# A change to a kernel

A Trainium2 kernel in raw Bass. Each change is traced through the code before it is run; then its result is given, and at the end why.

## The inputs

From the reference program:

~~~python
D_MODEL = 1024
BATCH = 1
SEQ = 512
DEPTH = 2
CTX_LEN = 256
GRID_W = 64
N_BRANCH = 4
BRANCH_W = D_MODEL // N_BRANCH
MLA_HEADS = 4
MLA_NOPE = 64
MLA_ROPE = 32
MLA_V = 64
MLA_Q_LORA = 256
MLA_KV_LORA = 128
ML_HEADS = 4
ML_DH = 64
ML_CONV = 3
ML_CHUNK = 64
GLA_HEADS = 4
GLA_DK = 32
GLA_DV = 64
GLA_RANK = 16
GLA_TAU = 16.0
GLA_CHUNK = 64
DIFF_HEADS = 4
DIFF_DQK = 32
DIFF_DV = 64
ROPE_DIM = 32
ROPE_BASE = 10000.0
Q_BLOCK = 128
N_EXPERTS = 16
EC_CAPACITY = 2
EXPERT_FF = 1408
NEG_BIG = -1e30
EPS = 1e-6
MLA_COLS = (MLA_Q_LORA, MLA_KV_LORA, MLA_ROPE)
ML_COLS = (2 * ML_HEADS * ML_DH, ML_HEADS * ML_DH, ML_HEADS * ML_DH, 2 * ML_HEADS, 2 * ML_HEADS)
GLA_COLS = (GLA_HEADS * GLA_DK, GLA_HEADS * GLA_DK, GLA_HEADS * GLA_DV, GLA_HEADS * GLA_DV, 2 * GLA_RANK)
DIFF_COLS = (DIFF_HEADS * 2 * DIFF_DQK, DIFF_HEADS * 2 * DIFF_DQK, DIFF_HEADS * DIFF_DV)
MIXER_COLS = (sum(MLA_COLS), sum(ML_COLS), sum(GLA_COLS), sum(DIFF_COLS))
N_IN = sum(MIXER_COLS)
~~~

The reference program's inputs, by name, type and shape:

~~~text
x: float32 [1, 512, 1024]
c: float32 [1, 1024]
ctx: float32 [1, 256, 1024]
c_ctx: float32 [1024]
w_ada: float32 [2, 1024, 6144]
b_ada: float32 [2, 6144]
g_mix_pre: float32 [2, 1024]
g_mix_post: float32 [2, 1024]
g_ffn_pre: float32 [2, 1024]
g_ffn_post: float32 [2, 1024]
w_in: float32 [2, 1024, 3024]
g_q_lat: float32 [2, 256]
w_uq: float32 [2, 256, 384]
g_kv_lat: float32 [2, 128]
w_ukv: float32 [2, 128, 512]
w_conv: float32 [2, 3, 512]
b_conv: float32 [2, 512]
b_igate: float32 [2, 2, 4]
b_fgate: float32 [2, 2, 4]
g_mlstm_out: float32 [2, 256]
w_alpha2: float32 [2, 2, 16, 128]
b_alpha: float32 [2, 2, 128]
g_gla_out: float32 [2, 256]
diff_lambda: float32 [2, 4, 32]
g_diff_out: float32 [2, 256]
w_branch: float32 [2, 4, 256, 1024]
w_gate: float32 [2, 1024, 4096]
b_gate: float32 [2, 4096]
w_out: float32 [2, 1024, 1024]
w_router: float32 [2, 1024, 16]
w_e_gate: float32 [2, 16, 1024, 1408]
w_e_up: float32 [2, 16, 1024, 1408]
w_e_down: float32 [2, 16, 1408, 1024]
~~~

## The kernel

This version passes the check below. Parts that the changes do not touch are left out, as marked.

~~~python
import math
from contextlib import ExitStack
import numpy as np
import concourse.bass as bass
from concourse import mybir
F32 = mybir.dt.float32
ALU = mybir.AluOpType
AF = mybir.ActivationFunctionType
AX = mybir.AxisListType
P = 128
D = 1024
KD = D // P
CTX, LAT = 256, 512
T = CTX + LAT
NT = T // P
CT = CTX // P
DEPTH = 2
# ... lines 18 to 28 left out
ADA_FIRST = 4
# ... lines 30 to 34 left out
PIECE = {(0, f"ada{_q}"): _q for _q in range(ADA_FIRST)}
N_IN, N_EXP = [ADA_FIRST], []
for _L in range(DEPTH):
    for _i, _name in enumerate(layer_pieces(_L)):
        PIECE[_L, _name] = N_IN[_L] + _i
    N_EXP.append(N_IN[_L] + len(layer_pieces(_L)))
    N_IN.append(N_EXP[_L] + PIECES_EXP * NE)
W_IN_SPLIT = (456, 512, 512, 304, 512, 512, 256)
# ... lines 43 to 89 left out
        self.eng, self.sems, self.own = eng, sems, own
# ... lines 91 to 100 left out
    def nth(self, name, by=1):
        return self.value(name, by)
# ... lines 103 to 108 left out
def hybrid_layers(nc, I, out, stop=None):
    ctx = ExitStack()
    with ctx:
        def sb(name, cols):
            return ctx.enter_context(nc.sbuf_tensor(name, [P, cols], F32))
        X = sb("X", NT * D)[:, :].rearrange("p (t d) -> p t d", t=NT)
# ... lines 115 to 121 left out
        work = sb("work", WORK_W)
# ... lines 123 to 130 left out
        f_rows = [nc.dram_tensor(f"f_rows{L}", (T - first_row[L], D), F32, kind="Internal").ap() for L in range(DEPTH)]
        x_rows = nc.dram_tensor("x_rows", (LAT, D), F32, kind="Internal").ap()
# ... lines 133 to 138 left out
        def pk(name):
            s, w = PK[name]
            return packs[:, s:s + w]
        ident, ones = cc("ident"), cc("ones")
# ... lines 143 to 151 left out
        sems = {n: ctx.enter_context(nc.semaphore(n)) for n in names}
# ... lines 153 to 166 left out
        EXP_DOWN = (4, 4, 3)
        def slot(n, w=512, k=KD):
            s = (n % SLOTS) * SLOT
            return ring[:, s:s + k * w].rearrange("p (k n) -> p k n", k=k)
# ... lines 171 to 176 left out
        marks = {}
# ... lines 178 to 186 left out
        def segs(L, queries=False):
# ... lines 188 to 227 left out
        a_ql = area(0, 2 * T).rearrange("p (i t) -> p i t", i=2)
        a_kv = area(2 * T, T)
        a_sq = area(3 * T, 3 * T).rearrange("p (i t) -> p i t", i=3)
        a_krf = area(6 * T, T)
# ... lines 232 to 258 left out
        gI, gF = area(13504, T), area(13504 + T, T)
        g_q, g_k = area(0, T), area(T, T)
# ... lines 261 to 286 left out
        o_x = area(8 * D, NT * D).rearrange("p (t d) -> p t d", t=NT)
        e_xn = area(0, NT * D).rearrange("p (t d) -> p t d", t=NT)
        e_junk = area(6 * D, 1024)
# ... lines 290 to 294 left out
        xr = X.rearrange("p t d -> p (t d)")
        e_affT, e_wk, e_mk, e_cu = (xr[:, i * T:(i + 1) * T] for i in range(4))
        e_sel = xr[:, 0:NT * CAPS].rearrange("p (t j) -> p t j", t=NT)
        e_ta = xr[:, NT * CAPS:NT * (CAPS + 2)].rearrange("p (t c) -> p t c", t=NT)
        e_rows = xr[:, NT * (CAPS + 2):NT * (CAPS + 2) + D]
        e_hid = xr[:, 4 * T:4 * T + FF]
        e_sg = xr[:, 4 * T + FF:4 * T + FF + 1024].rearrange("p (b n) -> p b n", b=2)
# ... lines 302 to 307 stand in the diff
        s_A = small[:, 128:160].rearrange("p (s j k) -> p s j k", s=2, j=2)
        s_G = small[:, 160:192].rearrange("p (s j k) -> p s j k", s=2, j=2)
        s_B = small[:, 192:224].rearrange("p (s j k) -> p s j k", s=2, j=2)
# ... lines 311 to 313 left out
        s_r = small[:, 242:248]
# ... lines 315 to 338 left out
        def _(pe):
# ... lines 340 to 351 left out
            def all_free(kind):
                pe.wait_ge(sems[kind + "_free"], st[kind])
# ... lines 354 to 356 left out
            def stir(kind, n):
                start, of = rings[kind][-1]
                if st[kind] - start >= len(of):
                    pe.wait_ge(sems[kind + "_free"], st[kind] - len(of) + 1)
                stir_bank(ring_bank(kind, st[kind]), n)
            def used(n, kind="a"):
                piece_done[n] = (kind + "_done", st[kind])
            def fm(w, c0, M, off, n):
                b = job("a")
                for k in range(KD):
                    ins = pe.matmul(b[0:M, 0:n], w[:, k, c0:c0 + M], HT[:, k, off:off + n], start=(k == 0), stop=(k == KD - 1))
                ins.then_inc(sems["a_done"], 1)
            def tm(w, c0, n, t):
# ... lines 370 to 372 left out
                ins.then_inc(sems["a_done"], 1)
            def transpose_tiles(kind, src, tiles, rows=P):
                b = job(kind)
                for i, t in enumerate(tiles):
                    ins = pe.transpose(b[0:rows, i * P:(i + 1) * P], src(t), ident)
# ... lines 378 to 380 left out
            def norm_transposes(L, xn):
                pe.wait_ge(sems["xn"], c.nth("xn", 1))
                for k in range(KD):
                    for off, n in SEG:
                        transpose_tiles("a", lambda t: xn[:, t, k * P:(k + 1) * P], seg_tiles(off, n))
                ring("a", (0, 1, 2))
            def turn_tile(t, xn):
                pe.wait_ge(sems["xn"], c.nth("xn"))
# ... lines 389 to 395 stand in the diff
                pe.wait_ge(w_in[n % SLOTS], landings(n))
            def ada_rows(q):
                n = PIECE[0, f"ada{q}"]
                weights(n)
                b = job("a")
                w = slot(n)
# ... lines 402 to 404 left out
                ins.then_inc(sems["a_done"], 1)
                used(n)
            def ada_turn(q):
# ... lines 408 to 412 left out
                ins.then_inc(sems["a_done"], 1)
            def merge_units(L, count):
                for _ in range(count):
# ... lines 416 to 420 left out
                    if d4 == 0 and off == chunks(L)[0]:
                        if half == 0:
                            pe.wait_ge(sems["branch_done"], 4 * L + n_ + 1)
                        weights(n)
                        pe.wait_ge(sems[f"wbr{m % 2}"], 16 * (4 * L + m // 2 + 1))
                    w = slot(n)
# ... lines 427 to 433 left out
                    if d4 == 3 and off == chunks(L)[-1]:
                        used(n, "g")
            def finish_transposes(y):
                pe.wait_ge(sems["y_ready"], c.nth("y_ready"))
# ... lines 438 to 452 stand in the diff
                        for i in rows:
                            ins = pe.matmul(b[:, t:t + 1], a_sq[:, i, t * P:(t + 1) * P], ones[:, 0:1],
                                            start=(i == rows[0]), stop=(i == rows[-1]))
# ... lines 456 to 464 stand in the diff
                def queries(t):
                    b = job("d")
                    for i in range(2):
                        ins = pe.matmul(b[:, 0:384], a_ql[:, i, t * P:(t + 1) * P], uq[:, i, :], start=(i == 0), stop=(i == 1))
                    ins.then_inc(sems["d_done"], 1)
                first = [t for t in QT if t >= CT]
# ... lines 471 to 473 left out
                for t in range(NT):
                    ins = pe.transpose(b[:, t * 32:(t + 1) * 32], a_krf[0:32, t * P:(t + 1) * P], ident[0:32, 0:32])
                ins.then_inc(sems["d_done"], 1)
                for t in first[1:] + [t for t in QT if t < CT]:
                    queries(t)
                for t in range(NT):
                    b = job("a")
                    pe.matmul(b[:, :], a_kv[:, t * P:(t + 1) * P], pk("w_ukv"), start=True, stop=True).then_inc(sems["a_done"], 1)
# ... lines 482 to 500 left out
            def attention(L, items, maps, q, k, p, PT, v):
# ... lines 502 to 520 left out
                def weigh(i, it):
                    pe.wait_ge(sems["d_free"], marks["T", L, maps, it])
# ... lines 523 to 559 left out
            def mlstm(L):
                n0 = PIECE[L, "ml0"]
# ... lines 562 to 591 left out
                for h in range(4):
                    products(h, 0)
                    for j in range(NT):
# ... lines 595 to 603 left out
                        for d in range(2):
                            ts = ml_tiles(L, d, j)
# ... lines 606 to 614 left out
            def gla(L):
                n0 = PIECE[L, "gl0"]
# ... lines 617 to 633 left out
                for d in range(2):
                    for off, n in SEG:
                        b = job("a")
                        pe.matmul(b[:, 0:n], wa[0:16, d, :], g_a[0:16, d, off:off + n], start=True, stop=True).then_inc(sems["a_done"], 1)
# ... lines 638 to 679 left out
            def diff(L):
                n0 = PIECE[L, "df0"]
# ... lines 682 to 710 left out
            def merge(L):
# ... lines 712 to 721 left out
                def project(t):
                    for half in range(2):
# ... lines 724 to 727 left out
                        ins.then_inc(sems["a_done"], 1)
                def route(t):
                    pe.wait_ge(sems["a_free"], marks["turned", t][0])
                    pe.wait_ge(sems["t_free"], marks["turned", t][1])
# ... lines 732 to 737 left out
                weights(PIECE[L, "wo0"])
                weights(PIECE[L, "wo1"])
                for i, t in enumerate(QT):
                    project(t)
                    if i == len(QT) - 1:
                        used(PIECE[L, "wo0"])
                        used(PIECE[L, "wo1"])
# ... lines 745 to 755 stand in the diff
                for j in range(len(QS)):
                    pe.wait_ge(sems["diag"], c.nth("diag"))
                    for half in range(2):
                        b = job("a")
                        for k in range(4):
                            ins = pe.matmul(b[:, k * P:(k + 1) * P], ones, diag[:, j, half * 4 + k, :], start=True, stop=True)
                        ins.then_inc(sems["a_done"], 1)
            def moe(L):
                pe.wait_ge(sems["aff"], c.nth("aff"))
                for off, n in QS:
                    b = job("d")
                    for i, t in enumerate(seg_tiles(off, n)):
                        ins = pe.transpose(b[0:NE, i * P:(i + 1) * P], e_aff[:, t, :], ident)
                    ins.then_inc(sems["d_done"], 1)
                stir("a", 64 if len(QS) == 2 else 44)
# ... lines 771 to 776 left out
                pe.wait_ge(sems["a_free"], st["a"])
                pe.wait_ge(sems["d_free"], st["d"])
                pe.wait_ge(sems["t_free"], st["t"])
                cap = CAPS if len(QS) == 2 else CAP_L
                two = cap == 64
                n0 = N_EXP[L]
# ... lines 783 to 798 left out
                def expert(e, last):
# ... lines 800 to 829 left out
                    def down(i):
# ... lines 831 to 833 left out
                        kk = EXP_DOWN[i]
# ... lines 835 to 883 left out
            for L in range(DEPTH):
                SEG, QS, QT = segs(L), segs(L, True), qtiles(L)
                pe.wait_ge(sems["pack_in"], 16 * (L + 1))
                if L == 0:
# ... lines 888 to 893 left out
                    norm_transposes(L, e_xn)
                mla(L)
                mlstm(L)
                gla(L)
                diff(L)
                merge(L)
# ... lines 900 to 910 stand in the diff
        def _(act):
            c = Order(act, sems, "act_order")
            st = {"unit": 0}
            def do(*a, **kw):
                c.seq(act.activation(*a, **kw))
            def copy(dst, src):
                c.seq(act.activation(dst, src, AF.Copy))
            def bank():
                return ring_bank("a", c.n["a_done"] - 1)
            def ada_rows(q):
                act.wait_ge(sems["a_done"], c.nth("a_done"))
                b = bank()
                copy(s_mrow[:, q % 2, :], b[:, :])
                act.sem_inc(sems["a_free"], 1)
                act.sem_inc(sems["mrow"], 1)
            def ada_turn(q):
                act.wait_ge(sems["a_done"], c.nth("a_done"))
# ... lines 928 to 930 left out
                act.sem_inc(sems["a_free"], 1)
# ... lines 932 to 943 left out
            def square(src, t, junk):
                do(junk, src, AF.Square, accum_out=s_ssq[:, t:t + 1])
            def tile_root(t):
                root("ms", s_rt[:, t:t + 1], s_ms[:, t:t + 1], "rt")
            def evict_tile(t, s):
                j = 0 if t >= CT else 1
                act.wait_ge(sems["a_done"], c.nth("a_done"))
                b = bank()
                for k in range(4):
                    do(HT[:, k, t * P:(t + 1) * P], b[:, k * P:(k + 1) * P], AF.Identity,
                       scale=s_A[:, s, j, k:k + 1], bias=s_B[:, s, j, k:k + 1])
                act.sem_inc(sems["a_free"], 1)
            def root(need, dst, src, ready):
                act.wait_ge(sems[need], c.nth(need))
                do(dst, src, AF.Sqrt)
                act.sem_inc(sems[ready], 1)
            def norm_mod(L, s):
                for k in range(KD):
                    for off, n in SEG:
                        act.wait_ge(sems["a_done"], c.nth("a_done"))
                        b = bank()
                        j = 0 if off else 1
                        do(HT[:, k, off:off + n], b[:, 0:n], AF.Identity, scale=s_A[:, s, j, k:k + 1], bias=s_B[:, s, j, k:k + 1])
                        act.sem_inc(sems["a_free"], 1)
            def softplus_parts(dst, src, need, ready):
                act.wait_ge(sems[need], c.nth(need))
                do(dst, src, AF.Abs)
# ... lines 971 to 1004 stand in the diff
                for t in range(NT):
                    act.wait_ge(sems["a_done"], c.nth("a_done"))
                    b = bank()[:, :].rearrange("p (h c) -> p h c", h=4)
                    do(a_ktm[:, t, :, 0:64], b[:, :, 0:64], AF.Copy, scale=s_lat[:, 1, t:t + 1])
                    do(a_v[:, t, :, :], b[:, :, 64:128], AF.Copy, scale=s_lat[:, 1, t:t + 1])
                    act.sem_inc(sems["a_free"], 1)
                act.sem_inc(sems["mla_kv"], 1)
                for h in range(4):
                    for off, n in QS:
                        act.wait_ge(sems["a_done"], c.nth("a_done"))
                        b = bank()
                        copy(a_qT[0:96, h, off:off + n], b[0:96, 0:n])
                        act.sem_inc(sems["a_free"], 1)
                    for off, n in SEG:
                        act.wait_ge(sems["a_done"], c.nth("a_done"))
                        b = bank()
                        copy(a_kT[0:96, h, off:off + n], b[0:96, 0:n])
                        act.sem_inc(sems["a_free"], 1)
                softmax(L, [(h, t) for h in range(4) for t in QT], 1, lambda b, m: a_P[:, b, :], 96 ** -0.5)
                finish(L)
            def softmax(L, items, maps, p, scale):
                for i, it in enumerate(items):
                    if maps == 1 and L == 0 and i >= 3:
                        ada_step(i - 3)
                    if i >= 2:
                        act.wait_ge(sems["d_done"], marks[("T", L, maps, items[i - 2])])
# ... lines 1031 to 1050 left out
            def mlstm(L):
                for i in range(4):
                    for off, n in (QS if i < 2 else SEG):
                        act.wait_ge(sems["a_done"], c.nth("a_done"))
# ... lines 1055 to 1057 left out
                        act.sem_inc(sems["a_free"], 1)
                act.sem_inc(sems["ml_raw"], 1)
                for t in range(NT):
                    act.wait_ge(sems["a_done"], c.nth("a_done"))
# ... lines 1062 to 1065 left out
                    act.sem_inc(sems["a_free"], 1)
# ... lines 1067 to 1094 left out
            def gla(L):
                for off, n in SEG:
                    act.wait_ge(sems["a_done"], c.nth("a_done"))
# ... lines 1098 to 1100 left out
                    act.sem_inc(sems["a_free"], 1)
                for off, n in QS:
                    act.wait_ge(sems["a_done"], c.nth("a_done"))
                    b = bank()
                    copy(g_q[:, off:off + n], b[:, 0:n])
                    act.sem_inc(sems["a_free"], 1)
                for off, n in SEG:
                    act.wait_ge(sems["a_done"], c.nth("a_done"))
                    b = bank()
                    copy(g_k[:, off:off + n], b[:, 0:n])
                    act.sem_inc(sems["a_free"], 1)
                for t in range(NT):
                    act.wait_ge(sems["a_done"], c.nth("a_done"))
# ... lines 1114 to 1117 left out
                    act.sem_inc(sems["a_free"], 1)
                for d in range(2):
                    for off, n in SEG:
                        act.wait_ge(sems["a_done"], c.nth("a_done"))
                        b = bank()
                        do(g_lg[:, d, off:off + n], b[:, 0:n], AF.Identity, bias=pk("b_alpha")[:, d:d + 1])
                        act.sem_inc(sems["a_free"], 1)
# ... lines 1125 to 1142 left out
            def diff(L):
# ... lines 1144 to 1146 left out
                for t in range(NT):
                    act.wait_ge(sems["a_done"], c.nth("a_done"))
                    b = bank()
                    copy(d_tm[:, t, :], b[:, :])
                    act.sem_inc(sems["a_free"], 1)
                for t in range(NT):
                    act.wait_ge(sems["a_done"], c.nth("a_done"))
                    b = bank()
                    copy(d_v[:, t, :, :], b[:, 0:256].rearrange("p (h c) -> p h c", h=4))
                    act.sem_inc(sems["a_free"], 1)
                act.sem_inc(sems["mla_tm"], 1)
                gates(L, DF_GAP)
                for i in range(2):
                    for off, n in QS:
                        act.wait_ge(sems["a_done"], c.nth("a_done"))
                        b = bank()
                        copy(d_q[:, i, off:off + n], b[:, 0:n])
                        act.sem_inc(sems["a_free"], 1)
                    for off, n in SEG:
                        act.wait_ge(sems["a_done"], c.nth("a_done"))
                        b = bank()
                        copy(d_k[:, i, off:off + n], b[:, 0:n])
                        act.sem_inc(sems["a_free"], 1)
                softmax(L, [(h, t) for h in range(4) for t in QT], 2, lambda b, m: d_P[:, b, m, :], 32 ** -0.5)
                finish(L, DF_END)
            def merge(L):
# ... lines 1173 to 1176 left out
                for x, t in enumerate(QT):
                    for half in range(2):
                        act.wait_ge(sems["a_done"], c.nth("a_done"))
# ... lines 1180 to 1182 left out
                        act.sem_inc(sems["a_free"], 1)
# ... lines 1184 to 1187 left out
                    act.wait_ge(sems["x_new"], c.nth("x_new"))
# ... lines 1189 to 1192 left out
            def rows(row):
                for j in range(len(QS)):
                    for half in range(2):
                        act.wait_ge(sems["a_done"], c.nth("a_done"))
                        b = bank()
                        copy(row[:, j, half * 512:half * 512 + 512], b[:, :])
                        act.sem_inc(sems["a_free"], 1)
                    act.sem_inc(sems["grow"], 1)
            def moe(L):
# ... lines 1202 to 1215 left out
                def turned(g):
# ... lines 1217 to 1220 left out
                def expert():
                    hidden(0)
                    hidden(1)
                    if cap == 64:
                        turned(0)
                    hidden(2)
                    if cap == 64:
                        turned(1)
                        turned(2)
                    act.wait_ge(sems["idx_now"], c.nth("idx_now"))
                    act.wait_ge(sems["ys"], c.nth("ys", 3))
                    do(e_ys[0:cap, 0:512], banks[6][0:cap, :], AF.Copy, scale=s_sel[0:cap, 1:2])
# ... lines 1233 to 1235 left out
                with act.Fori(0, NE) as e:
                    c.begin(e, per)
                    expert()
                    c.e = None
# ... lines 1240 to 1260 stand in the diff
                SEG, QS, QT = segs(L), segs(L, True), qtiles(L)
                act.wait_ge(sems["pack_in"], 16 * (L + 1))
                if L == 0:
                    act.wait_ge(sems["sc_zero"], 1)
                    do(s_sc[:, :, 0:2], s_cs, AF.Silu)
                    act.sem_inc(sems["silc"], 1)
                    for t in range(NT):
                        square(X[:, t, :], t, V_N["junk"])
# ... lines 1269 to 1271 left out
                        ada_rows(q)
                        if q > 0:
                            ada_turn(q - 1)
                    ada_turn(ADA_FIRST - 1)
                    act.wait_ge(sems["amod"], 1)
                    norm_mod(L, 0)
                else:
                    act.wait_ge(sems["x_saved"], 16 * (LAT // P))
                mla(L)
                mlstm(L)
                gla(L)
                diff(L)
                merge(L)
                moe(L)
        @block.vector
        def _(dve):
# ... lines 1288 to 1290 left out
            def bank():
                return ring_bank("d", c.n["d_done"] - 1)
            def tt(o_, a, b, op):
                S(dve.tensor_tensor(o_, a, b, op))
            def ts(o_, a, s1, op0, s2=None, op1=None):
                if op1 is None:
                    S(dve.tensor_scalar(o_, a, s1, None, op0))
                else:
                    S(dve.tensor_scalar(o_, a, s1, s2, op0, op1))
            def copy(o_, a):
                S(dve.tensor_copy(o_, a))
# ... lines 1302 to 1305 left out
            def norm_all(xn, src):
                dve.wait_ge(sems["ssq"], c.nth("ssq"))
                ts(s_ms, s_ssq, 1.0 / D, ALU.mult, EPS, ALU.add)
                dve.sem_inc(sems["ms"], 1)
                dve.wait_ge(sems["rt"], c.nth("rt"))
                S(dve.reciprocal(s_r, s_rt))
                for t in range(NT):
                    ts(xn[:, t, :], src[:, t, :], s_r[:, t:t + 1], ALU.mult)
                dve.sem_inc(sems["xn"], 1)
            def factor(t):
                ts(s_ms[:, t:t + 1], s_ssq[:, t:t + 1], 1.0 / D, ALU.mult, EPS, ALU.add)
# ... lines 1317 to 1326 stand in the diff
                n = c.nth("t_done")
                dve.wait_ge(sems["t_done"], n)
                h = HT[:, 4:KD, t * P:(t + 1) * P]
                tt(h, ring_bank("t", n - 1)[:, :].rearrange("p (k c) -> p k c", k=4),
                   s_A[:, s, j, 4:KD].unsqueeze(2).to_broadcast([P, 4, P]), ALU.mult)
                tt(h, h, s_B[:, s, j, 4:KD].unsqueeze(2).to_broadcast([P, 4, P]), ALU.add)
                dve.sem_inc(sems["t_free"], 1)
            def diagonals(s, diag):
                for i, (off, n) in enumerate(QS):
                    for k in range(KD):
                        ts(diag[:, i, k, :], ident, s_G[:, s, 0 if off else 1, k:k + 1], ALU.mult)
                    dve.sem_inc(sems["diag"], 1)
            def residual(t, y, row):
                i = 0 if t >= CT else 1
                stt(y[:, t, :], y[:, t, :], s_r[:, t:t + 1], row[:, i, :], ALU.mult, ALU.mult)
                tt(o_x[:, t, :], o_x[:, t, :], y[:, t, :], ALU.add)
                dve.sem_inc(sems["x_new"], 1)
# ... lines 1344 to 1388 left out
            def attention(L, items, maps, p, PT, y, scale):
# ... lines 1390 to 1405 left out
                def turned(i, it):
# ... lines 1407 to 1442 left out
            def head_norm(y, sc):
                t0 = QT[0]
# ... lines 1445 to 1503 left out
            def mlstm(L):
# ... lines 1505 to 1549 left out
                for h in range(4):
# ... lines 1551 to 1570 left out
                    t0, nq = QT[0], len(QT)
# ... lines 1572 to 1667 left out
            def diff(L):
# ... lines 1669 to 1684 left out
                finish(L, 3, d_y, pk("g_diff"), 1.0 - lam0, DF_END)
            def merge(L):
# ... lines 1687 to 1690 left out
                dve.wait_ge(sems["grow"], c.nth("grow", len(QS)))
                dve.wait_ge(sems["x_back"], 16 * (2 + L))
                for i, t in enumerate(QT):
                    dve.wait_ge(sems["yo"], c.nth("yo"))
                    tt(s_ssq[:, t:t + 1], s_ssq2[:, 0, t:t + 1], s_ssq2[:, 1, t:t + 1], ALU.add)
                    factor(t)
# ... lines 1697 to 1703 stand in the diff
                dve.wait_ge(sems["d_done"], c.nth("d_done"))
                b = bank()
                lg = b[:, t0 * NE:NT * NE].rearrange("p (t e) -> p t e", t=nq)
                S(dve.tensor_reduce(s_soft[:, 0, 0:nq], lg, AX.X, ALU.max))
                a = e_aff[:, t0:NT, :]
# ... lines 1709 to 1716 left out
                for off, n in QS:
                    dve.wait_ge(sems["d_done"], c.nth("d_done"))
                    b = bank()
# ... lines 1720 to 1745 left out
            def moe(L):
                route(L)
                t0, nq = QT[0], len(QT)
# ... lines 1749 to 1814 left out
                per = {"silu": 3, "gu": 6, "chosen": 1, "rows_t": 1, "ys": 3, "put": 1,
                       "dve_order": 2 + len(QS) + 2 + 3 + (cap == 64) + 3 * len(QS) + 1 + 2}
# ... lines 1817 to 1823 left out
                n, more = len(QT), L + 1 < DEPTH
                if more:
                    dve.wait_ge(sems["pack_in"], 16 * (L + 2))
                    ts(pk("b_gate"), pk("b_gate"), 0.5, ALU.mult)
# ... lines 1828 to 1842 stand in the diff
            S(dve.memset(s_sc, 0.0))
            dve.sem_inc(sems["sc_zero"], 1)
            dve.wait_ge(sems["x_in"], 48)
            S(dve.memset(s_hs, 1.0))
            S(dve.memset(s_ms, 1.0))
            for L in range(DEPTH):
                SEG, QS, QT = segs(L), segs(L, True), qtiles(L)
                if L == 0:
                    dve.wait_ge(sems["pack_in"], 16)
                    ts(pk("b_gate"), pk("b_gate"), 0.5, ALU.mult)
                    norm_all(e_xn, X)
# ... lines 1854 to 1863 left out
        def _(pool):
            c = Order(pool, sems, "pool_order")
            def moe(L):
                t0 = qtiles(L)[0]
# ... lines 1868 to 1871 left out
                pool.dma_start(tiles(f_rows[L]), facc[:, t0:NT, :]).then_inc(sems["zeroed"], 16)
                for i, t in enumerate(range(t0, NT)):
                    pool.wait_ge(sems["xn"], xn_first(L) + i + 1)
                    pool.dma_start(xn_rows[L][i * P:(i + 1) * P, :], e_xn[:, t, :]).then_inc(sems["xn_stored"], 16)
                pool.wait_ge(sems["xn_stored"], c.nth("xn_stored", 16 * (NT - t0)))
# ... lines 1877 to 1900 left out
                    gather()
                    scatter()
                    c.e = None
# ... lines 1904 to 1911 stand in the diff
                pool.dma_start(m_rows[L][:, 1, :], m_M[4:8, 1, :]).then_inc(sems["ml_stored"], 16)
                pool.wait_ge(sems["ml_stored"], 32 * (L + 1))
                pool.dma_start(m_bc[0], m_rows[L][0].partition_broadcast(P)).then_inc(sems["ml_bc0"], 16)
# ... lines 1915 to 1917 left out
            for L in range(DEPTH):
# ... lines 1919 to 1941 left out
        def _(sp):
            sp.dma_start(const[:, :], I["const"]).then_inc(sems["const_in"], 16)
            sp.dma_start(packs[:, :], I["pack"][0]).then_inc(sems["pack_in"], 16)
            sp.dma_start(s_cs, I["cs"].rearrange("p (k j) -> p k j", k=KD)).then_inc(sems["x_in"], 16)
            sp.dma_start(X[:, CT:NT, :], I["x"][0].rearrange("(t p) d -> p t d", p=P)).then_inc(sems["x_in"], 16)
            sp.dma_start(X[:, 0:CT, :], I["ctx"][0].rearrange("(t p) d -> p t d", p=P)).then_inc(sems["x_in"], 16)
            def stream(L, name):
                n = PIECE[L, name]
                w, src = source(L, name)
                if n >= SLOTS:
                    need(sp, n - SLOTS)
                sp.dma_start(slot(n, w), src.rearrange("(k p) n -> p k n", p=P)).then_inc(w_in[n % SLOTS], 16)
            def stream_branch(L, n_, half):
                m = 2 * n_ + half
                if 8 * L + m >= 2:
                    l, prev = divmod(8 * L + m - 2, 8)
                    need(sp, PIECE[l, f"mg{prev // 2}{prev % 2}"])
                sp.dma_start(wbr[:, m % 2, :, :], I["w_branch"][L, n_, :, 512 * half:512 * half + 512].rearrange("(i p) n -> p i n", p=P)
                             ).then_inc(sems[f"wbr{m % 2}"], 16)
            for q in range(ADA_FIRST):
                stream(0, f"ada{q}")
# ... lines 1963 to 1972 stand in the diff
                        sp.wait_ge(sems["branch_done"], 4 * (L + 1))
                        if L == 0:
                            sp.dma_start(o_x[:, CT:NT, :], I["x"][0].rearrange("(t p) d -> p t d", p=P)).then_inc(sems["x_back"], 16)
                            sp.dma_start(o_x[:, 0:CT, :], I["ctx"][0].rearrange("(t p) d -> p t d", p=P)).then_inc(sems["x_back"], 16)
                        else:
                            sp.wait_ge(sems["x_saved"], 16 * (LAT // P))
                            sp.dma_start(o_x[:, CT:NT, :], x_rows.rearrange("(t p) d -> p t d", p=P)).then_inc(sems["x_back"], 16)
                n0 = N_EXP[L]
                def piece(e, i):
                    if i < 6:
                        s = (i // 2) * 512
                        src = I[("w_e_gate", "w_e_up")[i % 2]][L, e, s * D:(s + EXP_W[i]) * D].rearrange("(p x) -> p x", p=P)
                        sp.dma_start(run(n0 + i, KD * EXP_W[i]), src).then_inc(sems[f"w_in{(n0 + i) % SLOTS}"], 16)
                    else:
                        r = (i - 6) * 512
                        kk = EXP_DOWN[i - 6]
                        src = I["w_e_down"][L, e, r * D:(r + kk * P) * D].rearrange("(p x) -> p x", p=P)
                        sp.dma_start(run(n0 + i, kk * D), src).then_inc(sems[f"w_in{(n0 + i) % SLOTS}"], 16)
                def freed(e, i):
# ... lines 1992 to 1994 left out
                    if i < 6:
                        sp.wait_ge(sems["gu"], e * 6 + (L * NE * 6 + i + 1))
                    else:
                        sp.wait_ge(sems["ys"], e * 3 + (L * NE * 3 + i - 6 + 1))
                for i in range(PIECES_EXP):
# ... lines 2000 to 2004 left out
                    if i == SLOTS - 1 and L + 1 < DEPTH:
                        sp.wait_ge(sems["aff"], L + 1)
                        sp.dma_start(packs[:, :], I["pack"][L + 1]).then_inc(sems["pack_in"], 16)
# ... lines 2008 to 2012 left out
            for i, t in enumerate(range(CT, NT)):
                sp.wait_ge(sems["x_new"], last + i + 1)
                sp.dma_start(out[0, i * P:(i + 1) * P, :], o_x[:, t, :]).then_inc(sems["out_done"], 16)
            sp.wait_ge(sems["out_done"], 16 * (LAT // P))
def key_pieces(t):
    return [(0, CTX)] if t < CT else [(0, 512), (512, T - 512)]
def ml_tiles(L, d, j):
    first = CT if L == DEPTH - 1 else 0
    if d == 0:
        ts = range(j, NT)
    elif j < CT:
        ts = list(range(0, j + 1)) + list(range(CT, NT))
    else:
        ts = range(CT, j + 1)
# ... lines 2027 to 2072 left out
    L = w.shape[0]
# ... lines 2074 to 2086 left out
    L, E, d, f = w.shape
# ... lines 2088 to 2090 left out
    L, E, f, d = w.shape
# ... lines 2092 to 2096 left out
    I = {k: np.ascontiguousarray(v) for k, v in inputs.items()}
# ... lines 2098 to 2113 left out
~~~

## The check

Each version is built for the chip and then run in the instruction-level simulator with its race detector on. The run must end, and the outputs must be finite and agree with the reference within bounds. A version can fail by a data race, a semaphore race, a deadlock, NaN or inf, wrong values, a read of memory that it has not written, or a refusal by the build. The simulator fills memory that was never written with NaN and refuses most reads of bytes that still belong to an earlier tile.

## Change 1, to the kernel above

~~~diff
--- before.py
+++ after.py
@@ -302,6 +302,8 @@
         e_row = xr[:, 0:2048].rearrange("p (j n) -> p j n", j=2)
         e_diag = xr[:, 2048:4096].rearrange("p (j k c) -> p j k c", j=2, k=KD)
         facc = YTr.rearrange("p (t d) -> p t d", t=NT)
+        n_xn = xr[:, 4096:6144].rearrange("p (j n) -> p j n", j=2)
+        turns = list(range(CT, NT)) + list(range(CT))
         s_cs = small[:, 0:16].rearrange("p (k j) -> p k j", k=KD)
         s_sc = small[:, 660:660 + KD * 32].rearrange("p (k j) -> p k j", k=KD)
         s_mod = [small[:, a:a + 96].rearrange("p (m j) -> p m j", m=48) for a in (32, 660 + KD * 32)]
@@ -389,7 +391,7 @@
                 for kk, kind in enumerate("at"):
                     b = job(kind)
                     for i in range(4):
-                        ins = pe.transpose(b[:, i * P:(i + 1) * P], xn[:, t, (4 * kk + i) * P:(4 * kk + i + 1) * P], ident)
+                        ins = pe.transpose(b[:, i * P:(i + 1) * P], xn[:, (4 * kk + i) * P:(4 * kk + i + 1) * P], ident)
                     ins.then_inc(sems[kind + "_done"], 1)
                 marks["turned", t] = (st["a"], st["t"])
             def weights(n):
@@ -438,15 +440,35 @@
                 for i in range(2):
                     for off, n in QS:
                         transpose_tiles("d", lambda t: y[:, t, i * P:(i + 1) * P], seg_tiles(off, n))
+            def latents_ahead(L, x):
+                n0 = PIECE[L, "mla0"]
+                w = slot(n0, W_IN_SPLIT[0])
+                pair = turns[2 * (x // 2):2 * (x // 2) + 2]
+                if x == 0:
+                    weights(n0)
+                if x % 2 == 0:
+                    for t in pair:
+                        pe.wait_ge(sems["a_free"], marks["turned", t][0])
+                        pe.wait_ge(sems["t_free"], marks["turned", t][1])
+                off = pair[0] * P
+                if x in (0, 2):
+                    for i in range(2):
+                        fm(w, i * P, P, off, 2 * P)
+                else:
+                    fm(w, 256, P, off, 2 * P)
+                    fm(w, 384, 72, off, 2 * P)
+                if x == 4:
+                    used(n0)
             def mla(L):
                 n0 = PIECE[L, "mla0"]
-                weights(n0)
                 w = slot(n0, W_IN_SPLIT[0])
-                for i in range(2):
-                    for off, n in QS:
-                        fm(w, i * P, P, off, n)
-                for off, n in SEG:
-                    fm(w, 256, P, off, n)
+                if L == 0:
+                    weights(n0)
+                    for i in range(2):
+                        for off, n in QS:
+                            fm(w, i * P, P, off, n)
+                    for off, n in SEG:
+                        fm(w, 256, P, off, n)
                 def squares_of(rows, tiles):
                     b = job("a")
                     for t in tiles:
@@ -456,9 +478,10 @@
                     ins.then_inc(sems["a_done"], 1)
                 pe.wait_ge(sems["mla_q"], c.nth("mla_q"))
                 squares_of((0, 1), QT)
-                for off, n in SEG:
-                    fm(w, 384, 72, off, n)
-                used(n0)
+                if L == 0:
+                    for off, n in SEG:
+                        fm(w, 384, 72, off, n)
+                    used(n0)
                 pe.wait_ge(sems["mla_c"], c.nth("mla_c"))
                 squares_of((2,), range(NT))
                 uq = pk("w_uq").rearrange("p (i n) -> p i n", i=2)
@@ -745,11 +768,11 @@
                     if i >= 2:
                         route(QT[i - 2])
                     if i >= 1:
-                        turn_tile(QT[i - 1], e_xn)
+                        turn_tile(QT[i - 1], e_xn[:, QT[i - 1], :])
                 stir("a", 7)
                 route(QT[-2])
                 stir("a", 4)
-                turn_tile(QT[-1], e_xn)
+                turn_tile(QT[-1], e_xn[:, QT[-1], :])
                 stir("a", 7)
                 route(QT[-1])
             def gate_rows(diag):
@@ -900,11 +923,12 @@
                 moe(L)
                 gate_rows(e_diag)
                 if L + 1 < DEPTH:
-                    for t in range(NT):
-                        stir("a", 40 if t == 0 else 14)
-                        turn_tile(t, e_xn)
-                    stir("a", 8)
-                    all_free("a")
+                    for x, t in enumerate(turns):
+                        stir("a", (40, 14, 14, 4, 4, 4)[x])
+                        turn_tile(t, n_xn[:, x % 2, :])
+                        if x >= 2:
+                            latents_ahead(L + 1, x - 2)
+                    latents_ahead(L + 1, 4)
                     all_free("t")
             marks["a_total"] = st["a"]
         @block.scalar
@@ -971,34 +995,50 @@
                 do(dst, dst, AF.Exp, scale=-1.0)
                 do(dst, dst, AF.Ln, bias=ones[0:dst.shape[0], 0:1])
                 act.sem_inc(sems[ready], 1)
+            def latents(dst, sq, gain, off, n):
+                act.wait_ge(sems["a_done"], c.nth("a_done"))
+                b = bank()
+                do(sq[:, off:off + n], b[:, 0:n], AF.Square)
+                do(dst[:, off:off + n], b[:, 0:n], AF.Identity, scale=gain)
+                act.sem_inc(sems["a_free"], 1)
+            def rotary_and_gates(off, n):
+                act.wait_ge(sems["a_done"], c.nth("a_done"))
+                b = bank()
+                copy(a_krf[0:32, off:off + n], b[0:32, 0:n])
+                copy(gI[0:8, off:off + n], b[32:40, 0:n])
+                copy(gF[0:8, off:off + n], b[64:72, 0:n])
+                act.sem_inc(sems["a_free"], 1)
+            def latents_ahead(x):
+                off = turns[2 * (x // 2)] * P
+                if x in (0, 2):
+                    for i in range(2):
+                        latents(a_ql[:, i, :], a_sq[:, i, :], pk("g_q")[:, i:i + 1], off, 2 * P)
+                    if x == 2:
+                        act.sem_inc(sems["mla_q"], 1)
+                else:
+                    latents(a_kv, a_sq[:, 2, :], pk("g_kv"), off, 2 * P)
+                    if x == 4:
+                        act.sem_inc(sems["mla_c"], 1)
+                    rotary_and_gates(off, 2 * P)
             def mla(L):
-                def latents(dst, sq, gain, off, n):
-                    act.wait_ge(sems["a_done"], c.nth("a_done"))
-                    b = bank()
-                    do(sq[:, off:off + n], b[:, 0:n], AF.Square)
-                    do(dst[:, off:off + n], b[:, 0:n], AF.Identity, scale=gain)
-                    act.sem_inc(sems["a_free"], 1)
                 def roots(i, tiles, width):
                     act.wait_ge(sems["a_done"], c.nth("a_done"))
                     b = bank()
                     do(s_lat[:, i, tiles[0]:tiles[-1] + 1], b[:, tiles[0]:tiles[-1] + 1], AF.Sqrt, scale=1.0 / width, bias=cc("eps"))
                     act.sem_inc(sems["a_free"], 1)
                     act.sem_inc(sems["mla_r"], 1)
-                for i in range(2):
-                    for off, n in QS:
-                        latents(a_ql[:, i, :], a_sq[:, i, :], pk("g_q")[:, i:i + 1], off, n)
-                act.sem_inc(sems["mla_q"], 1)
-                for off, n in SEG:
-                    latents(a_kv, a_sq[:, 2, :], pk("g_kv"), off, n)
-                act.sem_inc(sems["mla_c"], 1)
+                if L == 0:
+                    for i in range(2):
+                        for off, n in QS:
+                            latents(a_ql[:, i, :], a_sq[:, i, :], pk("g_q")[:, i:i + 1], off, n)
+                    act.sem_inc(sems["mla_q"], 1)
+                    for off, n in SEG:
+                        latents(a_kv, a_sq[:, 2, :], pk("g_kv"), off, n)
+                    act.sem_inc(sems["mla_c"], 1)
                 roots(0, QT, 256)
-                for off, n in SEG:
-                    act.wait_ge(sems["a_done"], c.nth("a_done"))
-                    b = bank()
-                    copy(a_krf[0:32, off:off + n], b[0:32, 0:n])
-                    copy(gI[0:8, off:off + n], b[32:40, 0:n])
-                    copy(gF[0:8, off:off + n], b[64:72, 0:n])
-                    act.sem_inc(sems["a_free"], 1)
+                if L == 0:
+                    for off, n in SEG:
+                        rotary_and_gates(off, n)
                 act.sem_inc(sems["mla_kr"], 1)
                 roots(1, range(NT), 128)
                 act.wait_ge(sems["mla_n"], c.nth("mla_n"))
@@ -1240,21 +1280,26 @@
                 c.finish_loop(NE)
                 rows(e_row)
                 n, more = len(QT), L + 1 < DEPTH
+                order = turns if more else QT
                 for x in range(n + 2 * more):
                     if x < n:
-                        t = QT[x]
+                        t = order[x]
                         act.wait_ge(sems[f"f_back{t}"], c.nth(f"f_back{t}", 16))
                         square(facc[:, t, :], t, e_junk)
                         act.sem_inc(sems["ssq"], 1)
                         tile_root(t)
                     if more and 1 <= x <= n:
                         act.wait_ge(sems["x_new"], c.nth("x_new"))
-                        square(o_x[:, QT[x - 1], :], QT[x - 1], e_junk)
+                        square(o_x[:, order[x - 1], :], order[x - 1], e_junk)
                         act.sem_inc(sems["ssq"], 1)
                     if more and x >= 2:
-                        evict_tile(QT[x - 2], 0)
+                        evict_tile(order[x - 2], 0)
                     if more and 1 <= x <= n:
-                        tile_root(QT[x - 1])
+                        tile_root(order[x - 1])
+                    if more and x >= 4:
+                        latents_ahead(x - 4)
+                if more:
+                    latents_ahead(4)
             act.wait_ge(sems["const_in"], 16)
             act.wait_ge(sems["x_in"], 48)
             for L in range(DEPTH):
@@ -1317,10 +1362,10 @@
                 dve.sem_inc(sems["ms"], 1)
                 dve.wait_ge(sems["rt"], c.nth("rt"))
                 S(dve.reciprocal(s_r[:, t:t + 1], s_rt[:, t:t + 1]))
-            def norm_tile(t):
+            def norm_tile(t, xn):
                 dve.wait_ge(sems["ssq"], c.nth("ssq"))
                 factor(t)
-                ts(e_xn[:, t, :], o_x[:, t, :], s_r[:, t:t + 1], ALU.mult)
+                ts(xn, o_x[:, t, :], s_r[:, t:t + 1], ALU.mult)
                 dve.sem_inc(sems["xn"], 1)
             def evict_half(t, s):
                 j = 0 if t >= CT else 1
@@ -1697,7 +1742,7 @@
                     residual(t, o_y, o_row)
                     if i:
                         evict_half(QT[i - 1], 1)
-                    norm_tile(t)
+                    norm_tile(t, e_xn[:, t, :])
                 evict_half(QT[-1], 1)
             def route(L):
                 t0, nq = QT[0], len(QT)
@@ -1828,15 +1873,16 @@
                     dve.wait_ge(sems["mod"], 3)
                     modulation(L + 1, 0, 0, 24)
                 dve.wait_ge(sems["grow"], c.nth("grow", len(QS)))
+                order = turns if more else QT
                 for x in range(n + 2 * more):
                     if x < n:
                         dve.wait_ge(sems["ssq"], c.nth("ssq"))
-                        factor(QT[x])
-                        residual(QT[x], facc, e_row)
+                        factor(order[x])
+                        residual(order[x], facc, e_row)
                     if more and x >= 2:
-                        evict_half(QT[x - 2], 0)
+                        evict_half(order[x - 2], 0)
                     if more and 1 <= x <= n:
-                        norm_tile(QT[x - 1])
+                        norm_tile(order[x - 1], n_xn[:, (x - 1) % 2, :])
                 if more:
                     modulation(L + 1, 1, 24, 48)
             dve.wait_ge(sems["const_in"], 16)
@@ -1904,8 +1950,12 @@
                 c.finish_loop(NE - 1)
                 scatter()
                 c.nth("rows_t")
-                for i, t in enumerate(range(t0, NT)):
-                    pool.dma_start(facc[:, t, :], f_rows[L][i * P:(i + 1) * P, :]).then_inc(sems[f"f_back{t}"], 16)
+                for t in (turns if t0 == 0 else range(t0, NT)):
+                    pool.dma_start(facc[:, t, :], f_rows[L][(t - t0) * P:(t - t0 + 1) * P, :]).then_inc(sems[f"f_back{t}"], 16)
+                if L + 1 < DEPTH:
+                    for i, t in enumerate(range(CT, NT)):
+                        pool.wait_ge(sems["x_new"], NT + i + 1)
+                        pool.dma_start(x_rows[i * P:(i + 1) * P, :], o_x[:, t, :]).then_inc(sems["x_saved"], 16)
             def bring_rows(L):
                 pool.wait_ge(sems["ml_m"], L + 1)
                 pool.dma_start(m_rows[L][:, 0, :], m_M[0:4, 0, :]).then_inc(sems["ml_stored"], 16)
@@ -1963,10 +2013,6 @@
             for L in range(DEPTH):
                 for name in layer_pieces(L):
                     stream(L, name)
-                    if name == "ml1" and L:
-                        for i, t in enumerate(range(CT, NT)):
-                            sp.wait_ge(sems["x_new"], 2 * NT * L - (LAT // P) + i + 1)
-                            sp.dma_start(x_rows[i * P:(i + 1) * P, :], o_x[:, t, :]).then_inc(sems["x_saved"], 16)
                     if name[:2] == "mg":
                         stream_branch(L, int(name[2]), int(name[3]))
                     if name == "wo0":
~~~

### Trace

1. The hunks in the diff's order.
 - Names: `n_xn` at X columns 4096..6144 (two slots of 1024), `turns` = 2,3,4,5,0,1.
 - PE `turn_tile` takes a 2-D `xn`.
 - PE gains `latents_ahead`, touching HT, slot of mla0, rings a, sems a_done/a_free/t_free. `mla` skips the same jobs at L=1.
 - The merge calls pass `e_xn[:, t, :]`. The PE tail loop runs over `turns` with the latents between, and `all_free("a")` is gone.
 - ACT: `latents` and `rotary_and_gates` are hoisted, and `latents_ahead` writes a_ql, a_kv, a_sq, a_krf, gI, gF and increments mla_q, mla_c. The moe tail is reordered and calls it.
 - DVE: `norm_tile(t, xn)`, tail order `turns`, destination `n_xn`.
 - Pool: f_back loads in `turns` order, and x_rows saves now on Pool with `x_new >= NT + i + 1`. SP loses these saves.

2. Does the bank order agree between PE and ACT? PE at L=0 tail: turn 2, turn 3, turn 4, la0 (2 jobs), turn 5, la1 (2), turn 0, la2 (2), turn 1, la3 (2), la4 (2). ACT: x=2 evict 2, x=3 evict 3, x=4 evict 4 then la0, x=5 evict 5 then la1, x=6 evict 0 then la2, x=7 evict 1 then la3, then la4. The a_done sequence is the same on both. In la1, PE runs `fm(w, 256...)` and `fm(w, 384, 72...)`, and ACT runs `latents` and `rotary_and_gates`. The counts match.

3. Can the pipeline stall? PE la0 waits `marks["turned", t]` for tiles 2 and 3. ACT evicts tile 3 at x=3, before it consumes la0's banks at x=4. DVE evicts index 1 at x=3. PE turn 4 needs xn of index 2, which DVE gives at x=3 after `evict_half(order[1])`, and that needs turn 3, already issued. la2 needs turns 4 and 5, la4 needs turns 0 and 1; both pairs were issued earlier. No cycle shows in the printed lines.

4. Is a slot of `n_xn` overwritten while PE transposes it? DVE at x=3 writes index 2 into slot 0, last used by index 0. `evict_half(order[0])` ran at x=2 on t_done, and the "t" transposes follow the "a" transposes of the same tile in PE order. That `t_done` wait closes it. Against `e_diag` (2048..4096) the range is disjoint.

5. Is HT complete before the latents' matmuls? Pair 0 covers columns 256..512, pair 1 512..768, pair 2 0..256. Each even x waits both halves of both tiles, and odd x follows in program order. For la4, x % 2 is 0 and the waits repeat. The removed `all_free("a")` is replaced by these marks for HT.

6. Does ACT read `pk("g_q")` of layer 1 before the pack landed? ACT's own `pack_in` wait for 32 comes later. DVE waits `sems["pack_in"], 16 * (L + 2)` ahead of its tail and then raises `x_new`, which ACT waits on before la0. The order is transitive through `x_new`.

7. Counts for the moved save: merge of layer 0 raises x_new 6 times and the tail follows `turns`, so tile 2 gives 7, 3 gives 8, 4 gives 9, 5 gives 10. Pool waits NT + i + 1 = 7..10 for tiles 2..5. The right tile is finished before each DMA reads it, so the values read are ready. When does the read end? x_saved tells.

8. What do the new early writes cover in `work`? T = 768.
 - a_ql 0..1536, a_kv 1536..2304, a_sq 2304..4608, a_krf 4608..5376.
 - e_xn is 0..6144; its layer-0 DMA reads were waited on by `xn_stored`, and the tail now normalises into X instead. e_junk is 6144..7168, disjoint from the latents.
 - o_x is area(8192, 6144), so 8192..14336; tile 5 is 13312..14336.
 - gI is 13504..14272 and gF 14272..15040.
 So gI lies wholly inside o_x tile 5, and the first 64 columns of gF lie there too. These are the first new writes that hit live data.

9. The trip at ACT x=5: `latents_ahead(1)`, off = 2·128 = 256. `copy(gI[0:8, off:off + n], b[32:40, 0:n])` writes work columns 13760..14016 on partitions 0..7, which are columns 448..704 of o_x tile 5. At la3, off = 512 gives 14016..14272. At la4, off = 0 gives gI 13504..13760 and gF 14272..14528, again inside tile 5.

10. Who else touches tile 5 at that moment? DVE `residual` and `norm_tile` of tile 5 precede its xn, PE's turn 5 waits on xn, and la1's matmuls follow it, so ACT's a_done wait orders DVE's accesses. ACT's own square of o_x tile 5 ran at x=4. Those close.
 The remaining reader is Pool's `pool.dma_start(x_rows[...], o_x[:, t, :]).then_inc(sems["x_saved"], 16)` with t = 5, released by x_new = 10. ACT's guard is `act.wait_ge(sems["x_saved"], 16 * (LAT // P))`, and it stands in the L=1 branch just before `mla(L)`, after all of `moe(0)`. The new calls sit in `moe(0)`, ahead of it.

11. Does another wait carry x_saved to ACT in time? From PE, ACT gets a_done. The printed waits behind it are xn, a_free, t_free and the landing of mla0's weights. SP streams mla0 without an x_saved wait; its x_saved wait is later, at wo0 of L=1. DVE's tail has ssq, grow, rt and t_done. None depends on the save. The DMA page of the Trainium skill says a DMA's data movement is proved only by its full completion semaphore, so issue on Pool's queue orders nothing. Lines 371-372 and the helper internals are left out, but the printed ones carry no such wait.

12. Remaining places: `mla` at L=1 takes roots in the same PE/ACT order (squares (0,1), then squares (2)). The f_back row index `(t - t0) * P` is right for both layers. `x_rows` is read by SP after x_saved 64. Operands of the new instructions keep legal start partitions 0, 32 and 64, and ACT reads PSUM.

13. Weighing: the order of banks, the counts and the pipeline close. The unclosed item is ACT's write of gI/gF at la1, la3 and la4 against the Pool DMA's read of o_x tile 5, with the only guard behind it. Nothing orders the pair on any schedule, so the race detector is expected to report it. If timing went badly, the saved residual rows would also be wrong, but the race would be met first. The forecast is a data race on `work` columns 13504..14336.

Verdict before the run: it fails with a data race (chance of passing: 5 in 100).

### Result

The version failed with a data race.

~~~text
RaceCondition: Single-core race (core 0)
WRITE(work) without proper synchronization with prior op READ(work) that updates x_saved to 64, but this WRITE only waited on x_saved >= 0. The prior op is SDMA packets on SWDGE queue 0 (qPoolDynamic) engines 0,1,2,3,4,5,6,7,8,9,10,11,12,13,14,15 (#54 on engine 0).
Prior Instruction I-17890 :  PL DMACopy wait:S[x_new]>=10 out=[dt.float32@x_rows_set+393216:[[1024, 128], [1, 1024]]] in=[dt.float32@work_set+13312:[[16896, 128], [1, 1024]]] queue=qPoolDynamic mode=Copy oob_is_err=True cce_op=AluOpType.bypass single_packet=False ant_dge_precooked=False  update:S[x_saved]+=16
Current Instruction I-10304 : ACT Activation wait:S[act_order]>=613 out=[dt.float32@work_set+13760:[[16896, 8], [1, 256]]] in=[dt.float32@psum_set+131072:[[4096, 8], [1, 256]], 0, 1, 0] func=ActivationFunctionType.Copy  update:S[act_order]++1
~~~

## Trying a fix

Steps 9 to 11 found this fault. The ACT write at `work` column 13760 is `gI` in `latents_ahead(1)`, and the prior read from 13312 is Pool's save of tile 5 after `x_new` 10. ACT had waited for `x_saved` 0, where 64 is required.

~~~diff
--- before.py
+++ after.py
@@ -1020,4 +1020,6 @@
                     if x == 4:
                         act.sem_inc(sems["mla_c"], 1)
+                    if x == 1:
+                        act.wait_ge(sems["x_saved"], 16 * (LAT // P))
                     rotary_and_gates(off, 2 * P)
             def mla(L):
~~~

All four saves must land before the first early `gI` or `gF` write, and the later ones follow on ACT. Pool needs only `x_new` 10, which DVE raises at its x=3, before ACT reaches the wait, so no cycle appears. The buffers behind the left-out lines 290 to 294 and the removed `all_free("a")` could still hide a second fault. The new wait adds no count, and the old one before `mla(L)` remains valid. Chance of passing: 80 in 100.

The patched version passed the check.

The run confirms that one wait for `x_saved` 64 closes the race and that neither feared second fault fails the check; the patched version was not run on a chip. The patch cures the fault. It gives up the overlap of the saves with ACT's work from the first `rotary_and_gates` of the tail onward. The later `x_saved` wait before `mla(1)` is now redundant and could go. One doubt of the forecast rested on the left-out lines 290 to 294; the other, the removed `all_free("a")`, stands in the diff.

## Why change 1 failed

The Trainium skill's DMA page gives the rule: only the full completion increment shows that a DMA is done. Before the change, ACT's `x_saved` wait in the L=1 branch stood ahead of these copies in `mla(1)`; the change moved the copies into `moe(0)` and left the wait behind. A chip is exposed too, because the save could store overwritten values that layer 1 reloads from `x_rows`. How often that would happen is not run.

The trace in hindsight. The forecast was right, with the true cause. Steps 8 to 11 decide it: the overlap of `gI` with tile 5, the write at 13760..14016, the save released at `x_new` 10, and the `x_saved` wait left behind. That the old wait stayed behind is read from the code, not from the message.

Step 9 is false in one part: "gF 14272..14528, again inside tile 5". Tile 5 ends at 14336, so only 14272..14336, 64 columns, lie inside. Step 13's "gI/gF at la1, la3 and la4" is too wide: `gF` is at 14528..14784 in la1 and 14784..15040 in la3, both outside tile 5, so only la4's `gF` overlaps.

Step 11 left helper internals open; the message's "only waited on x_saved >= 0" settles that doubt. The patched version's pass bears out step 3's finding of no cycle with the added wait in place as well.

To carry over. When writes are moved ahead of the place where they stood, list the waits they used to follow and compare the column ranges with every access to that memory that may still be open. Each such access must be ordered before the first moved write that overlaps it; for a DMA a wait for its full completion count does that.
